# A change to a kernel

A Trainium2 kernel in raw Bass. Each change is traced through the code before it is run; then its result is given, and at the end why.

## The inputs

From the reference program:

~~~python
D_MODEL = 1024
BATCH = 1
SEQ = 512
DEPTH = 1
DEC_BATCH = 1
DEC_SEQ = 1024
PAST_LEN = 128
D_RWKV = 512
RWKV_HEAD = 64
RWKV_HEADS = D_RWKV // RWKV_HEAD
W_LORA = 32
A_LORA = 32
G_LORA = 96
GN_EPS = 64e-5
C_CONV = 512
CONV_W = 31
LN_EPS = 1e-5
N_BRANCHES = 2
N_EXPERTS = 16
D_FF_EXPERT = 1024
CAPACITY_FACTOR = 2
RMS_EPS = 1e-6
RWKV_COLS = 3 * D_RWKV + 2 * W_LORA + 2 * A_LORA + G_LORA
IN_COLS = RWKV_COLS + 2 * C_CONV + N_BRANCHES * D_MODEL
kernel_name = "hybrid_rwkv7_conformer_ec_moe_encoder"
_drawn_inputs = setup_inputs
def setup_inputs(seed: int = 0) -> dict:
    key = jax.random.key(seed)
    ks = jax.random.split(key, 32)
    L, D, E, F = DEPTH, D_MODEL, N_EXPERTS, D_FF_EXPERT
    f32 = jnp.float32
    nrm = lambda k, shape, s: jax.random.normal(k, shape, f32) * s
    return {
        "x_prompt": nrm(ks[0], (BATCH, SEQ, D), 1.0),
        "x_sample": nrm(ks[1], (DEC_BATCH, DEC_SEQ, D), 1.0),
        "norm_mix": 1.0 + nrm(ks[2], (L, D), 0.05),
        "w_in": nrm(ks[3], (L, D, IN_COLS), D ** -0.5),
        "shift_mu_prev": jax.random.uniform(ks[4], (L, RWKV_COLS), f32, 0.0, 0.5),
        "shift_mu_next": jax.random.uniform(ks[5], (L, RWKV_COLS), f32, 0.0, 0.5),
        "decay_w0": jax.random.uniform(ks[6], (L, 2, D_RWKV), f32, -5.0, -1.0),
        "decay_up": nrm(ks[7], (L, 2, W_LORA, D_RWKV), 0.1),
        "iclr_a0": nrm(ks[8], (L, 2, D_RWKV), 0.1),
        "iclr_up": nrm(ks[9], (L, 2, A_LORA, D_RWKV), 0.1),
        "gate_up": nrm(ks[10], (L, G_LORA, D_RWKV), G_LORA ** -0.5),
        "k_k": 0.85 + nrm(ks[11], (L, D_RWKV), 0.05),
        "k_a": 1.0 + nrm(ks[12], (L, D_RWKV), 0.05),
        "r_k": nrm(ks[13], (L, RWKV_HEADS, RWKV_HEAD), 0.1),
        "lnx_w": 1.0 + nrm(ks[14], (L, D_RWKV), 0.05),
        "lnx_b": nrm(ks[15], (L, D_RWKV), 0.02),
        "w_o_rwkv": nrm(ks[16], (L, D_RWKV, D), D_RWKV ** -0.5),
        "dw_kernel": nrm(ks[17], (L, CONV_W, C_CONV), CONV_W ** -0.5),
        "dw_bias": nrm(ks[18], (L, C_CONV), 0.02),
        "conv_ln_w": 1.0 + nrm(ks[19], (L, C_CONV), 0.05),
        "conv_ln_b": nrm(ks[20], (L, C_CONV), 0.02),
        "w_o_conv": nrm(ks[21], (L, C_CONV, D), C_CONV ** -0.5),
        "w_out": nrm(ks[22], (L, D, D), D ** -0.5),
        "norm_ffn": 1.0 + nrm(ks[23], (L, D), 0.05),
        "router_w": nrm(ks[24], (L, D, E), D ** -0.5),
        "router_b": nrm(ks[25], (L, E), 0.01),
        "exp_w_gate": nrm(ks[26], (L, E, D, F), D ** -0.5),
        "exp_w_up": nrm(ks[27], (L, E, D, F), D ** -0.5),
        "exp_w_down": nrm(ks[28], (L, E, F, D), F ** -0.5),
        "norm_final": 1.0 + nrm(ks[29], (D,), 0.05),
    }
def setup_inputs(seed=0):
    import zlib
    import numpy as np
    out = dict(_drawn_inputs(seed))
    spreads = {}
    factors = {'decay_up': 4.592,
     'iclr_a0': 3.725,
     'k_k': 3.644,
     'k_a': 2.898,
     'lnx_w': 3.434,
     'lnx_b': 7.835,
     'dw_bias': 4.051,
     'conv_ln_b': 5.72,
     'router_b': 25.484,
     'conv_ln_w': 3.485,
     'norm_ffn': 2.703}
    for name, (base, spread) in spreads.items():
        noise = np.random.default_rng([zlib.crc32(name.encode()), seed]).standard_normal(out[name].shape)
        drawn = base * np.exp(spread * noise) if base else spread * noise
        out[name] = __import__('jax').numpy.asarray(drawn.astype(out[name].dtype))
    for name, factor in factors.items():
        out[name] = (out[name] * factor).astype(out[name].dtype)
    return out
~~~

## The kernel

This version passes the check below. Parts that the changes do not touch are left out, as marked.

~~~python
import numpy as np
import concourse.bass as bass
from concourse import mybir
from contextlib import ExitStack
F32 = mybir.dt.float32
U32 = mybir.dt.uint32
F32R = mybir.dt.float32r
ALU = mybir.AluOpType
ACT = mybir.ActivationFunctionType
AXIS = mybir.AxisListType
P = 128
D = 1024
KD = D // P
T_PROMPT, T_SAMPLE = 512, 1024
T = T_PROMPT + T_SAMPLE
BLK = 512
NB = T // BLK
DR = 512
HEADS, HD = 8, 64
HP = DR // P
LORA = 32
GLORA = 96
RWKV_COLS = 3 * DR + 4 * LORA + GLORA
CC = 512
CT = CC // P
TAPS = 31
PAD = TAPS // 2
E = 16
FF = 1024
CAP = [2 * T_PROMPT // E, 2 * T_SAMPLE // E]
CH = 64
NCH = T // CH
# ... lines 33 to 59 left out
def constants():
    c = np.zeros((P, N_CON_ALL), np.float32)
    def put(name, value, at=0):
# ... lines 63 to 70 left out
    for d in range(2):
        after = t[:, None] > t[None, :] if d == 0 else t[:, None] < t[None, :]
# ... lines 73 to 75 left out
        keep = np.ones((P, NCH))
        keep[:, T_PROMPT // CH - 1 if d == 0 else T_PROMPT // CH] = 0
        put("keep", keep, d * NCH)
    for n, b in enumerate((16, 32)):
        row, col = t[:, None] // b, t[None, :] // b
# ... lines 81 to 91 left out
        self.eng, self.sem, self.base, self.n = eng, sem, 0, 0
# ... lines 93 to 97 left out
    def link(self, ins):
        self.count(ins)
        self.wait()
# ... lines 101 to 103 left out
        self.base, self.n, self.per = self.origin + i * per, 0, per
# ... lines 105 to 107 left out
def repeat(eng, times, step, last=None):
# ... lines 109 to 113 left out
def allocate(nc, ctx, g):
    g.sb = lambda name, shape, dt=F32: ctx.enter_context(nc.sbuf_tensor(name, shape, dt))
# ... lines 116 to 119 left out
    def con(name, at=0, n=None, rows=slice(0, P)):
# ... lines 121 to 126 left out
    g.gates = nc.dram_tensor("gates_dram", (2 * D, T), F32).ap()
    g.conv_dram = nc.dram_tensor("conv_dram", (P, CT, T), F32).ap()
    g.sg_dram = nc.dram_tensor("sg_dram", (GLORA, T), F32).ap()
    g.features = nc.dram_tensor("features_dram", (2, NCH // 2, P, HP, 8 * CH), F32).ap()
    g.ba_tok = nc.dram_tensor("ba_tok_dram", (2, T, 2, HP, 2, CH), F32).ap()
    g.k_tok, g.y_dram = (nc.dram_tensor(f"{n}_dram", (2, T, DR), F32).ap() for n in ("k_tok", "y"))
    g.g_dram = nc.dram_tensor("g_dram", (2, NCH, HEADS * BLOCKS * PITCH), F32).ap()
# ... lines 134 to 140 stand in the diff
for _hp in range(HP):
    ORDER += [T_RKV + HP + _hp, T_RKV + 2 * HP + _hp, T_RKV + _hp, 2 * _hp + 1, 2 * _hp]
# ... lines 143 to 148 left out
    for hp, at in enumerate(GROUP_AT):
# ... lines 150 to 159 left out
        p, last = piece_at(s), piece_at(s - 1)
# ... lines 161 to 173 left out
    for i, at in enumerate(GROUP_AT):
# ... lines 175 to 180 left out
BASE = 16
# ... lines 182 to 187 left out
AHEAD, RING, LEVELS = 4, 5, 2
# ... lines 189 to 195 left out
    at = i % 2 if d == 0 else 1 - i % 2
# ... lines 197 to 218 left out
    e.masks, at = place(WORK_KEY, [P, N_CON_ALL - N_CON])
# ... lines 220 to 222 left out
    e.decay, at = place(at, [HD, 2, NCH, HP, 2])
# ... lines 224 to 226 left out
    e.GB, at = several(at, [P, BASE, BASE], 2)
    e.XB, at = several(at, [P, BASE, 2, BASE], 2)
    (e.outer, e.outer_v), at = several(at, [P, BASE, BASE], 2)
# ... lines 230 to 234 left out
    at = WORK_CIN
# ... lines 236 to 239 left out
    at = WORK_CONV
# ... lines 241 to 243 left out
def scan_front(nc, a, g):
    e = Memory()
    front_tiles(g, e)
    sem = nc.alloc_semaphore
# ... lines 248 to 255 left out
    def mk(name, at=0, n=None):
# ... lines 257 to 279 left out
    def diagonal(sp, i):
# ... lines 281 to 283 left out
        done = e.l_g_last if i == NCH - 1 else e.l_g[m % 2]
# ... lines 285 to 290 left out
    def products(pe, d, j, first, second):
        featured(pe, d, j)
        AR, KB = e.AR, e.KB
# ... lines 294 to 311 left out
    def products_c(pe, j, pair):
        AR, KB = e.AR, e.KB
# ... lines 314 to 328 left out
        for x, n, count, name, at in (((G_, 0, 2, "mask_a", 0), (M_, 1, 1, "mask_b", 0)) if d == 0 else
                                      ((RB_, 0, 1, "mask_a", 3 * HD), (M_, 1, 2, "mask_b", 2 * HD))):
# ... lines 331 to 354 left out
    def invert_first(dve, ch):
        tt = nc.vector.tensor_tensor
# ... lines 357 to 359 left out
        for q in range(BASE - 2, 0, -1):
            right = BASE - 1 - q
# ... lines 362 to 370 left out
def project(nc, a, g, block, e):
    with ExitStack() as ctx:
        sb = lambda name, shape, dt=F32: ctx.enter_context(nc.sbuf_tensor(name, shape, dt))
        sem = nc.alloc_semaphore
        h_high, h_low = sb("h_high", [P, KD, T], F32R), sb("h_low", [P, KD, T], F32R)
        w = sb("w", [P, KD * P])
        w_high = [sb(f"w_high{j}", [P, KD * P], F32R) for j in range(2)]
# ... lines 378 to 381 left out
        side, rank_rest_rows = slice(0, 2 * LORA), slice(2 * LORA, P)
# ... lines 383 to 391 left out
        AR, KB = pairs(part[11]), pairs(part[12])
# ... lines 393 to 409 left out
        up_in, w_in, w_high_done, w_split = sem("p_up_in"), sem("p_w_in"), sem("p_w_high_done"), sem("p_w_split")
# ... lines 411 to 430 left out
        tok = lambda b: slice(b * BLK, (b + 1) * BLK)
        units = small_units()
        order = sorted(units)
# ... lines 434 to 549 left out
        def _(pe):
# ... lines 551 to 595 left out
            def bonus(q, out):
# ... lines 597 to 601 left out
            def turn(p, j, out):
                done, src = ((l_a, AR[:, :, 0, :]), (v_b, KB[:, :, 1, :]), (v_k, KB[:, :, 0, :]))[j]
# ... lines 604 to 1062 left out
MIX_TILES = 2 * KD
QT = BLK // P
def scan(nc, a, g, block, e):
    with ExitStack() as ctx:
        sb = lambda name, shape, dt=F32: ctx.enter_context(nc.sbuf_tensor(name, shape, dt))
        sem = nc.alloc_semaphore
# ... lines 1069 to 1074 left out
        for tiles, name, shape, n in ((e.ALL, "all", [P, HP, 5, CH], RING), (e.PY, "py", [P, HEADS, CH], RING),
                                      (e.X0, "x0_", [P, HP, 2, CH], 2), (e.NL, "nl", [P, LEVELS, HP, CH], 2)):
# ... lines 1077 to 1085 left out
        cv, lnw, lnb, ya = g.cv, g.lnw, g.lnb, g.ya
        c_sums, c_more, c_inv = ya[0], ya[1], ya[2]
        in_fe = lambda d, s: [FE[d][s][:, q, :, :].rearrange("p x t -> p (x t)") for q in range(QT)]
        yb, vt, sq = in_fe(0, 0), in_fe(1, 0), in_fe(0, 1)
        small = sb("small", [P, 4, QT, HEADS])
        heads = lambda v: v.rearrange("p (h c) -> p h c", c=HD)
        each = lambda v: v.unsqueeze(2).to_broadcast([P, HEADS, HD])
# ... lines 1093 to 1120 left out
        def _(sp):
# ... lines 1122 to 1132 left out
            def keys(i):
                for d in DIRS:
                    if i >= 2:
                        sp.wait_ge(v_f[d], i - 1)
                    rows = slice(chunk_of(d, i) * CH, (chunk_of(d, i) + 1) * CH)
                    sp.dma_start(PRE[d][i % 2][HD:P, :, :].rearrange("p h c -> p (h c)"), g.k_tok[d, rows, :])\
                      .then_inc(l_k[d][i % 2], 16)
            def values(i):
                for d in DIRS:
                    if i >= 2:
                        sp.wait_ge(m_s[d], i - 1)
                    rows = slice(chunk_of(d, i) * CH, (chunk_of(d, i) + 1) * CH)
# ... lines 1145 to 1235 left out
        def _(pe):
# ... lines 1237 to 1266 left out
            def solve(d, i):
                pe.wait_ge(a_x[d], i * LEVELS + LEVELS)
                landed(pe, l_t, d, i, 32)
                if d == 0:
                    ahead = min(i + 1 + AHEAD, NCH)
# ... lines 1272 to 1379 left out
        def _(act):
# ... lines 1381 to 1401 left out
            def store(d, i):
                act.wait_ge(a_y[d], i + 1)
                rows = slice(chunk_of(d, i) * CH, (chunk_of(d, i) + 1) * CH)
# ... lines 1405 to 1415 left out
            def conv_silu(i):
                act.wait_ge(c_normed, i + 1)
                nc.scalar.activation(cv[:, i, :], cv[:, i, :], ACT.Silu, bias=g.v("conv_ln_b", i),
                                     scale=g.v("conv_ln_w", i))
# ... lines 1420 to 1424 left out
            def root():
                act.wait_ge(f_summed, QT)
                nc.scalar.activation(small[:, 2, :, :], small[:, 1, :, :], ACT.Sqrt, bias=g.c("eps", 1, 1),
                                     scale=1.0 / HD).then_inc(f_rooted, 1)
# ... lines 1429 to 1460 left out
        def _(pool):
# ... lines 1462 to 1464 left out
            def invert(m, half=None):
# ... lines 1466 to 1476 left out
                for q in range(BASE - 2, 0, -1):
                    right = BASE - 1 - q
# ... lines 1479 to 1525 left out
        def _(dve):
            tt = nc.vector.tensor_tensor
            ident = mk("ident_pair").unsqueeze(1).to_broadcast([P, HP, HD])
            def started():
                for d in DIRS:
                    for par, r in enumerate(ROWS):
                        keep = mk("keep", d * NCH, NCH)[r, :].unsqueeze(2).to_broadcast([HD, NCH, HP])
# ... lines 1533 to 1612 left out
            def extra(q):
# ... lines 1614 to 1688 left out
def mixing(nc, a, g):
    SLOTS = MIX_TILES * NB
    SEG = 2 * E
    with ExitStack() as ctx:
        sb = lambda name, shape, dt=F32: ctx.enter_context(nc.sbuf_tensor(name, shape, dt))
        sem = nc.alloc_semaphore
        w = [g.ahead[1][:, j * D:(j + 1) * D] for j in range(2)]
        w_high = [sb(f"x_w_high{j}", [P, D], F32R) for j in range(2)]
# ... lines 1697 to 1712 stand in the diff
        sg, gup = sb("x_sg", [GLORA, BLK]), sb("x_gup", [GLORA, DR])
        small = [sb(f"x_small{j}", [P, 4, HEADS]) for j in range(QT)]
# ... lines 1715 to 1718 left out
        rs = sb("x_rs", [P, 6, QT])
# ... lines 1720 to 1727 left out
        g_in, x0_in = [sem(f"x_g_in{j}") for j in range(3)], [sem(f"x_x0_in{j}") for j in range(3)]
        y_in, yb_in = [sem(f"x_y_in{j}") for j in range(QT)], [sem(f"x_yb_in{j}") for j in range(2)]
        sg_in, gup_in, cv_in, c_in = (sem(f"x_{n}") for n in ("sg_in", "gup_in", "cv_in", "c_in"))
        x_stored, h_stored = [sem(f"x_x_stored{j}") for j in range(2)], [sem(f"x_h_stored{j}") for j in range(2)]
        w_high_done, w_split, tiles, halves = (sem(f"x_{n}") for n in ("w_high_done", "w_split", "tiles", "halves"))
        ab_read, mixed, m_high_done, m_split, x_done = (
            sem(f"x_{n}") for n in ("ab_read", "mixed", "m_high_done", "m_split", "x_done"))
        p_sum, p_weighed, p_shifted = sem("x_p_sum"), sem("x_p_weighed"), sem("x_p_shifted")
        centred, squared, summed, rooted, normed, extra, done, gate, turned, y_high_done, y_split = (
            sem(f"x_{n}") for n in ("centred", "squared", "summed", "rooted", "normed", "extra", "done", "gate",
# ... lines 1738 to 1741 left out
        scored, lg_copied, lg_turned, x_turned, x_squared, x_copied, x_summed, x_rooted, h_done = (
            sem(f"x_{n}") for n in ("scored", "lg_copied", "lg_turned", "x_turned", "x_squared", "x_copied",
                                    "x_summed", "x_rooted", "h_done"))
        shifted, exped, weighed, aff_t, filled, picked, picked_t, kept = (
            sem(f"x_{n}") for n in ("shifted", "exped", "weighed", "aff_t", "filled", "picked", "picked_t", "kept"))
# ... lines 1747 to 1757 stand in the diff
        out_bank = lambda o: g.bank[o % 4]
        small_bank, turn_bank = g.bank[4], g.bank[6]
        gate_bank = lambda q: g.bank[(5, 7)[q % 2]]
        x_bank = g.banks[:, 5 * BLK:7 * BLK]
# ... lines 1762 to 1767 stand in the diff
        sum_bank, last_bank = g.bank[5], g.bank[6]
        square_at = lambda o: sq[3] if o == 0 else sq[(o - 1) % 3]
        squares_at = lambda j: (range(j - KD - 3, j - KD - 2) if KD + 3 <= j < MIX_TILES - 1 else
                                range(4, KD - 1) if j == MIX_TILES - 1 else ())
        with nc.Block() as block:
            @block.sync
            def _(sp):
                def load_w(s):
                    if s >= 2:
                        sp.wait_ge(w_split, s - 1)
                    sp.dma_start(w[s % 2], a["w_mix"][s % MIX_TILES, :, :]).then_inc(w_in[s % 2], 16)
                def load_gates(i):
# ... lines 1780 to 1787 stand in the diff
                    n, o = divmod(i, KD)
                    sp.dma_start(x0[i % 3][:], a["xT"][:, o, tok(n)]).then_inc(x0_in[i % 3], 16)
# ... lines 1790 to 1796 stand in the diff
                        sp.wait_ge(p_sum, t - 1)
                    sp.dma_start(yb[q % 2][:], g.y_dram[1, rows(n, q), :]).then_inc(yb_in[q % 2], 16)
                def load_sg(n):
                    if n >= 1:
                        sp.wait_ge(gate, QT * n)
                    sp.dma_start(sg[:], g.sg_dram[:, tok(n)]).then_inc(sg_in, 16)
                def load_ahead(n):
                    if n == 1:
                        sp.wait_ge(w_split, SLOTS)
                    sp.dma_start(g.ahead[n][:], a["ew"][0, n, :, :]).then_inc(g.w_ahead[n], 16)
                def load_cv(n):
                    sp.wait_ge(c_split, CT * n)
                    sp.dma_start(cv[:], g.conv_dram[:, :, tok(n)]).then_inc(cv_in, 16)
                def store_x(n, q):
                    sp.wait_ge(x_copied, QT * n + q + 1)
# ... lines 1812 to 1818 stand in the diff
                load_w(1)
                load_gates(0)
                load_gates(1)
                for s in range(SLOTS):
                    n, j = divmod(s, MIX_TILES)
# ... lines 1824 to 1849 left out
                for j in range(2):
                    sp.wait_ge(x_stored[j], 16 * QT * NB // 2)
                    sp.wait_ge(h_stored[j], 16 * QT * NB // 2)
            @block.gpsimd
            def _(pool):
                tt = nc.gpsimd.tensor_tensor
                def low(s):
                    pool.wait_ge(w_high_done, s + 1)
                    tt(w_low[s % 2][:], w[s % 2], w_high[s % 2][:].bitcast(F32), ALU.subtract).then_inc(w_split, 1)
                def both(n, q):
                    t = later(n, q)
                    pool.wait_ge(y_in[q], 32 * n)
                    pool.wait_ge(yb_in[q % 2], 16 * (t // 2 + 1))
                    tt(ya[q][:], ya[q][:], yb[q % 2][:], ALU.add).then_inc(p_sum, 1)
                def weigh(n, q):
                    t = later(n, q)
                    pool.wait_ge(normed, t + 1)
# ... lines 1867 to 1880 stand in the diff
                        pool.wait_ge(x_folded, o - 1)
# ... lines 1882 to 1884 left out
                pool.dma_start(norm[:], a["norms"][0:1, :].to_broadcast([P, D])).then_inc(c_in, 16)
# ... lines 1886 to 1889 left out
                for s in range(SLOTS):
                    n, j = divmod(s, MIX_TILES)
                    if s + 1 < SLOTS and by_pool(s + 1):
                        if not by_pool(s):
                            pool.wait_ge(w_split, s + 1)
# ... lines 1895 to 1902 left out
                    else:
                        for o in squares_at(j):
# ... lines 1905 to 1912 stand in the diff
                    pe.wait_ge(sg_in, 16 * (n + 1))
                    if n == 0 and q == 0:
                        pe.wait_ge(gup_in, 16)
                    if q >= 2:
                        pe.wait_ge(done, QT * n + q - 1)
                    elif n >= 2:
                        pe.wait_ge(*((x_copied, QT * (n - 1)) if q == 0 else (filled, n - 1)))
                    elif n == 1:
                        pe.wait_ge(done, QT * n - 1 + q)
                    nc.tensor.matmul(gate_bank(q)[:], sg[:, cols(q)], gup[:], start=True, stop=True).then_inc(gate, 1)
                def turn(n, q):
                    t = QT * n + q
                    pe.wait_ge(done, t + 1)
# ... lines 1926 to 1969 left out
                def turn_x(n, q):
                    pe.wait_ge(x_done, KD * (n + 1))
                    out = x_bank
                    if n == NB - 1:
                        out = end_bank(q)
                        pe.wait_ge(x_copied, QT * n + max(q - 1, 0))
                    elif q >= 1:
                        pe.wait_ge(x_copied, QT * n + q)
                    else:
                        pe.wait_ge(done, QT * (n + 2))
                        pe.wait_ge(y_split, QT * (n + 2))
                    for k in range(KD):
                        mm = nc.tensor.transpose(out[:, cols(k)], xt[:, k, cols(q)], g.c("ident"))
                    mm.then_inc(x_turned, 1)
# ... lines 1984 to 2085 left out
                n = NB - 1
                sum_squares(False)
# ... lines 2088 to 2096 stand in the diff
                def high(s):
                    act.wait_ge(w_in[s % 2], 16 * (s // 2 + 1))
                    if s >= 2:
                        act.wait_ge(tiles, s - 1)
                    nc.scalar.activation(w_high[s % 2][:], w[s % 2], ACT.Copy).then_inc(w_high_done, 1)
                def mix_high(n, j):
                    i = KD * n + j
                    act.wait_ge(mixed, i + 1)
                    if n >= 1 and j == 0:
                        act.wait_ge(tiles, MIX_TILES * n)
                    nc.scalar.activation(m_high[:, j, :], ga[i % 3][:], ACT.Copy).then_inc(m_high_done, 1)
# ... lines 2108 to 2117 left out
                def conv_silu(n):
                    for i in range(CT):
                        act.wait_ge(c_normed, later(n, i) + 1)
                        nc.scalar.activation(cv[:, i, :], cv[:, i, :], ACT.Silu, bias=g.v("conv_ln_b", i),
                                             scale=g.v("conv_ln_w", i)).then_inc(c_silu, 1)
# ... lines 2123 to 2133 left out
                def root(n, q):
                    act.wait_ge(summed, later(n, q) + 1)
                    nc.scalar.activation(small[q][:, 2, :], small[q][:, 1, :], ACT.Sqrt, bias=g.c("eps", 1, 1),
                                         scale=1.0 / HD).then_inc(rooted, 1)
# ... lines 2138 to 2161 left out
                def x_root(n, q):
                    act.wait_ge(x_squared, QT * n + q + 1)
                    nc.scalar.activation(rs[:, 1, q:q + 1], rs[:, 0, q:q + 1], ACT.Sqrt, bias=g.c("eps", 0, 1),
                                         scale=1.0 / D).then_inc(x_rooted, 1)
# ... lines 2166 to 2181 left out
                def end_copy(q):
                    t = QT * (NB - 1) + q
                    act.wait_ge(x_turned, t + 1)
                    if q < 2:
                        act.wait_ge(x_stored[q], 16 * (t // 2))
                        act.wait_ge(h_done, QT * (NB - 1))
                    nc.scalar.activation(x_at(NB - 1, q), end_bank(q), ACT.Copy).then_inc(x_copied, 1)
                def end_scale(q):
# ... lines 2190 to 2197 stand in the diff
                    nc.scalar.activation(lg[:], lg[:], ACT.Exp).then_inc(exped, 1)
                act.wait_ge(g.s_const, 32)
# ... lines 2200 to 2248 left out
                for q in range(QT):
                    end_copy(q)
# ... lines 2251 to 2256 stand in the diff
                tt, ts, stt = nc.vector.tensor_tensor, nc.vector.tensor_scalar, nc.vector.scalar_tensor_tensor
                def mix(n, j):
# ... lines 2259 to 2261 left out
                    dve.wait_ge(g_in[i % 3], 32 * (i // 3 + 1))
                    ch.count(tt(gb[i % 3][:], out_b[:], gb[i % 3][:], ALU.mult))
                    dve.wait_ge(tiles, MIX_TILES * n + j + 1)
                    tt(ga[i % 3][:], out_a[:], ga[i % 3][:], ALU.mult).then_inc(ab_read, 1)
                    ch.wait()
                    dve.wait_ge(ab_read, i + 1)
                    tt(ga[i % 3][:], ga[i % 3][:], gb[i % 3][:], ALU.add).then_inc(mixed, 1)
                def low(s):
                    dve.wait_ge(w_high_done, s + 1)
                    tt(w_low[s % 2][:], w[s % 2], w_high[s % 2][:].bitcast(F32), ALU.subtract).then_inc(w_split, 1)
                def mix_low(n, j):
                    i = KD * n + j
                    dve.wait_ge(m_high_done, i + 1)
                    tt(m_low[:, j, :], ga[i % 3][:], m_high[:, j, :].bitcast(F32), ALU.subtract).then_inc(m_split, 1)
                def add_x(n, o):
                    i = KD * n + o
                    dve.wait_ge(tiles, MIX_TILES * n + KD + o + 1)
# ... lines 2279 to 2288 left out
                def variance(n, q):
                    dve.wait_ge(squared, later(n, q) + 1)
                    nc.vector.tensor_reduce(small[q][:, 1, :], heads(sq[q]), AXIS.X, ALU.add).then_inc(summed, 1)
                def normalise(n, q):
# ... lines 2293 to 2295 left out
                    tt(heads(ya[q]), heads(ya[q]), each(small[q][:, 3, :]), ALU.mult).then_inc(normed, 1)
# ... lines 2297 to 2308 stand in the diff
                    dve.wait_ge(y_high_done, QT * n + q + 1)
# ... lines 2310 to 2321 left out
                def conv_low(n, i):
                    dve.wait_ge(c_high_done, CT * n + i + 1)
                    tt(c_low[:, i, :], cv[:, i, :], c_high[:, i, :].bitcast(F32), ALU.subtract).then_inc(c_split, 1)
# ... lines 2325 to 2383 left out
                def keep(n):
                    dve.wait_ge(picked_t, 2 - n)
                    r = slice(0, CAP[n])
                    if n == 0:
                        ts(g.pair[:], score_bank[:, E:2 * E], 2.0, g.c("pair_sum", HD, 1), ALU.mult, ALU.add)
                    nc.vector.tensor_copy(g.gate[r, n, :], score_bank[r, 0:E])
                    ts(g.index[r, n, :], score_bank[r, E:2 * E], float(T_PROMPT * n), None, ALU.add).then_inc(kept, 1)
# ... lines 2391 to 2407 left out
                for s in range(SLOTS):
# ... lines 2409 to 2453 left out
                    elif j >= KD:
                        rounds = range(3 * (j - KD), min(3 * (j - KD) + 3, CAP[1] // 8))
# ... lines 2456 to 2458 left out
                        if j == MIX_TILES - 2:
# ... lines 2460 to 2465 stand in the diff
                soften(n)
# ... lines 2467 to 2469 left out
                for m in range(CAP[0] // 8):
                    pick_eight(score_p, top_p, place_p, pairs, m)
# ... lines 2472 to 2477 stand in the diff
    with ExitStack() as ctx:
# ... lines 2479 to 2487 stand in the diff
        hid_parts = sb("e_hid_parts", [P, KD, 2 * SLOTS], F32R)
        fold = sb("e_fold", [CAP[0], D])
        hid = [sb(f"e_hid{j}", [P, SLOTS]) for j in range(2)]
# ... lines 2491 to 2505 stand in the diff
            sem(f"e_{n}") for n in ("down_done", "scaled", "added", "weights_ready", "folded", "joined"))
        FT = FF // P
        NT, LAST = T // P, E - 1
        x_out = [w[t // 2][:, (t % 2) * D:(t % 2 + 1) * D] for t in range(NT)]
        norm, junk = sb("e_norm", [P, D]), sb("e_junk", [P, D])
# ... lines 2511 to 2513 left out
        squared, rooted, inverted, normed = (sem(f"e_{n}") for n in ("squared", "rooted", "inverted", "normed"))
        merged, row_squared, row_rooted, row_inverted, row_normed = (
            sem(f"e_{n}") for n in ("merged", "row_squared", "row_rooted", "row_inverted", "row_normed"))
        def upcoming(e, n):
            return (e, n) if n < UNITS else (e + 1, n - UNITS)
        with nc.Block() as block:
            @block.sync
            def _(sp):
                def load(e):
                    for n in range(UNITS):
# ... lines 2524 to 2527 left out
                        if isinstance(e, int) and e == 0 and n == 2:
                            sp.wait_ge(fetched, 32)
                        sp.dma_start(w[n % RING][:], a["ew"][e, n, :, :]).then_inc(w_in[n % RING], 16)
                repeat(sp, E, load)
                sp.dma_start(norm[:], a["norms"][1:2, :].to_broadcast([P, D])).then_inc(norm_in, 16)
                sp.wait_ge(added, LAST * 32)
                for t in range(NT):
                    if t % 2 == 0:
                        sp.wait_ge(w_split, LAST * UNITS + RING + t // 2 + 1)
# ... lines 2537 to 2543 left out
            def _(pool):
                def fetch(e):
                    apart(pool, g, rows_ready, e + 1)
# ... lines 2547 to 2553 stand in the diff
                    for n in range(2):
                        pool.indirect_dma_start(g.xacc, bass.IndirectOffsetOnAxis(ap=put[n][:], axis=0), ye[n][:],
                                                None, compute_op=ALU.add).then_inc(added, 16)
                    apart(pool, g, added, e * 32 + 32)
                def rows_out():
                    pool.wait_ge(turned, 4 * E)
                    pool.wait_ge(weights_ready, E)
                    for n in range(2):
                        pool.indirect_dma_start(xe[n][0:CAP[n], :], None, g.xacc,
                                                bass.IndirectOffsetOnAxis(ap=last_row[n][:], axis=0))\
                          .then_inc(gathered, 16)
                    pool.wait_ge(stored, 16 * NT)
                    for n in (1, 0):
# ... lines 2567 to 2573 stand in the diff
                rows_out()
            @block.tensor
            def _(pe):
                def product(out, left, right, first, last):
                    nc.tensor.matmul(out, left[0], right[0], start=first, stop=False)
                    nc.tensor.matmul(out, left[0], right[1], start=False, stop=False)
                    return nc.tensor.matmul(out, left[1], right[0], start=False, stop=last)
                def turn(e, q):
# ... lines 2582 to 2590 left out
                    nc.tensor.transpose(both, tokens_p[:, q * P:(q + 1) * P], g.c("ident")).then_inc(turned, 1)
# ... lines 2592 to 2650 left out
            def _(act):
                def weights_high(e, n):
                    act.wait_ge(w_in[n % RING], e * 32 + (16 * (n // RING) + 16))
                    if n >= RING:
                        act.wait_ge(up_done, e * FT + 2 * ((n - RING) // 2) + 2)
                    elif n < 2:
                        act.wait_ge(up_done, e * FT)
                    elif not isinstance(e, int) or e > 0:
                        act.wait_ge(down_done, e * FT + (2 * n - 10))
                    nc.scalar.activation(w_high[n % RING][:], w[n % RING][:], ACT.Copy).then_inc(w_high_done, 1)
# ... lines 2661 to 2680 left out
                def root(lo, hi):
                    act.wait_ge(squared, hi)
                    nc.scalar.activation(stats[:, lo:hi, 1], stats[:, lo:hi, 0], ACT.Sqrt, bias=g.c("eps", 0, 1),
                                         scale=1.0 / D).then_inc(rooted, 1)
                def row_root(n):
# ... lines 2686 to 2690 left out
                    nc.scalar.activation(stats[r, t, 1:2], stats[r, t, 0:1], ACT.Sqrt, bias=g.c("eps", 0, 1, rows=r),
                                         scale=1.0 / D).then_inc(row_rooted, 1)
                def expert(e, more=True):
# ... lines 2694 to 2719 left out
                    if more:
# ... lines 2721 to 2725 left out
                        for n in range(2, RING):
                            weights_high(e + 1, n)
                    fold_low(e)
# ... lines 2729 to 2736 stand in the diff
                    weights_high(0, n)
                repeat(act, E, expert, lambda e: expert(e, False))
            @block.vector
            def _(dve):
                tt = nc.vector.tensor_tensor
# ... lines 2742 to 2748 stand in the diff
                      .then_inc(w_split, 1)
                def hidden_low(e, f):
                    dve.wait_ge(hid_high_done, e * FT + (f + 1))
                    for lo, hi, to in ((0, CAP[1], SLOTS + CAP[0]), (CAP[1], SLOTS, SLOTS)):
# ... lines 2753 to 2755 left out
                def tokens_low(e, q):
                    dve.wait_ge(x_high, e * 4 + (q + 1))
                    part = lambda low: xt[:, q::KD // 2, low, :]
                    tt(part(1), g.bank[4 + q][:, 0:2 * SLOTS].rearrange("p (k c) -> p k c", k=2),
                       part(0).bitcast(F32), ALU.subtract)\
                      .then_inc(x_split, 1)
                def scale(e):
# ... lines 2763 to 2794 left out
                def row_normalise(n):
                    r, t = slice(0, CAP[n]), NT + n
# ... lines 2797 to 2799 left out
                    nc.vector.scalar_tensor_tensor(ye[n][:], ye[n][:], stats[r, t, 2:3], norm[r, :], ALU.mult, ALU.mult)\
                        .then_inc(row_normed, 1)
                def finish(e):
                    dve.wait_ge(added, e * 32)
                    nc.vector.tensor_copy(own_row[:], g.index[0:CAP[0], 0, bass.ds(e, 1)])
                    for n in range(2):
                        ins = nc.vector.tensor_copy(wt[n][:], g.gate[0:CAP[n], n, bass.ds(e, 1)])
                    ins.then_inc(weights_ready, 1)
                    dve.wait_ge(norm_in, 16)
                    for t in range(9):
# ... lines 2810 to 2814 left out
                    for half in range(2):
                        c = slice(half * BLK, (half + 1) * BLK)
                        tt(ye[0][:, c], g.bank[half][0:CAP[0], :], fold[:, c], ALU.add).then_inc(joined, 1)
# ... lines 2818 to 2823 left out
                def expert(e, more=True):
# ... lines 2825 to 2841 left out
                    if more:
# ... lines 2843 to 2848 left out
                        for n in range(2, RING):
                            weights_low(e + 1, n)
                    if more:
# ... lines 2852 to 2858 stand in the diff
                    tokens_low(0, q)
                for n in range(2, RING):
                    weights_low(0, n)
                repeat(dve, E, expert, lambda e: expert(e, False))
def encoder(nc, a):
# ... lines 2864 to 2867 left out
    with ExitStack() as ctx:
        allocate(nc, ctx, g)
        with ExitStack() as mix:
            keep = lambda name, shape: ctx.enter_context(nc.sbuf_tensor(name, shape, F32))
            g.ends = keep("ends", [P, 2, HP, NCH])
            g.bonus = keep("bonus", [P, T // P, HEADS])
# ... lines 2874 to 2879 stand in the diff
                g.ya = [share(f"ya{j}", [P, DR]) for j in range(QT)]
            sems = nc.snapshot_sems()
            with ExitStack() as begin, nc.Block() as block:
                with ExitStack() as rates:
                    sb = lambda name, shape: rates.enter_context(nc.sbuf_tensor(name, shape, F32R))
# ... lines 2885 to 2887 left out
                g.work = begin.enter_context(nc.sbuf_tensor("work", [P, N_WORK], F32))
                e = scan_front(nc, a, g)
                project(nc, a, g, block, e)
                share_tiles()
                scan(nc, a, g, block, e)
# ... lines 2893 to 2898 stand in the diff
def laid_out(inputs):
    f = lambda name: np.asarray(inputs[name])
    x = np.concatenate([f("x_prompt")[0], f("x_sample")[0]], 0)
    col = lambda v, n: v.reshape(n, P).T
# ... lines 2903 to 2953 left out
~~~

## The check

Each version is built for the chip and then run in the instruction-level simulator with its race detector on. The run must end, and the outputs must be finite and agree with the reference within bounds. A version can fail by a data race, a semaphore race, a deadlock, NaN or inf, wrong values, a read of memory that it has not written, or a refusal by the build. The simulator fills memory that was never written with NaN and refuses most reads of bytes that still belong to an earlier tile.

## Change 1, to the kernel above

~~~diff
--- before.py
+++ after.py
@@ -134,7 +134,8 @@
     g.x_dram = nc.dram_tensor("x_dram", (NCH // 2, P, 2 * BASE * BASE), F32).ap()
     g.v_tok = nc.dram_tensor("v_tok_dram", (T, DR), F32).ap()
     g.xacc = nc.dram_tensor("xacc_dram", (T, D), F32).ap()
-    g.h2 = nc.dram_tensor("h2_dram", (T, D), F32).ap()
+    g.h2 = nc.dram_tensor("h2_dram", (T_PROMPT, D), F32).ap()
+    g.h2_far = nc.dram_tensor("h2_far_dram", (T_SAMPLE, D), F32).ap()
     g.s_const = ctx.enter_context(nc.semaphore("s_const"))
     g.passed = ctx.enter_context(nc.semaphore("s_passed"))
 ORDER = [T_LORA, T_LORA + 1]
@@ -1697,16 +1698,17 @@
         w_low = [sb(f"x_w_low{j}", [P, D], F32R) for j in range(2)]
         m_high, m_low = sb("x_m_high", [P, KD, BLK], F32R), sb("x_m_low", [P, KD, BLK], F32R)
         y_high, y_low = sb("x_y_high", [P, HP, BLK], F32R), sb("x_y_low", [P, HP, BLK], F32R)
-        c_high, c_low = sb("x_c_high", [P, CT, BLK], F32R), sb("x_c_low", [P, CT, BLK], F32R)
+        c_high, c_low = g.first_high[:].rearrange("p (i t) -> p i t", t=BLK), sb("x_c_low", [P, CT, BLK], F32R)
         xt = sb("x_xt", [P, KD, BLK])
-        ga = [sb(f"x_ga{j}", [P, BLK]) for j in range(3)]
-        gb = [sb(f"x_gb{j}", [P, BLK]) for j in range(3)]
+        gates_in = sb("x_gates_in", [P, 6 * BLK])
+        ga = [gates_in[:, j * BLK:(j + 1) * BLK] for j in range(3)]
+        gb = [gates_in[:, (3 + j) * BLK:(4 + j) * BLK] for j in range(3)]
         x0 = [sb(f"x_x0{j}", [P, BLK]) for j in range(3)]
         cv, cinv = g.cv, sb("x_cinv", [P, BLK])
         sq = [sb(f"x_sq{i}", [P, BLK]) for i in range(CT)]
         ya, lnw, lnb = g.ya, g.lnw, g.lnb
         yb = [sb(f"x_yb{j}", [P, DR]) for j in range(2)]
-        vt = [sb(f"x_vt{j}", [P, DR]) for j in range(QT)]
+        vt = [g.tokens[j // 2][:, (j % 2) * DR:(j % 2 + 1) * DR] for j in range(QT)]
         x = [sb(f"x_x{j}", [P, D]) for j in range(2)]
         h = [sb(f"x_h{j}", [P, D]) for j in range(2)]
         norm = sb("x_norm", [P, D])
@@ -1747,11 +1749,13 @@
         inverted, x_scaled = sem("x_inverted"), sem("x_x_scaled")
         x_tile_squared, x_folded, x_table = sem("x_x_tile_squared"), sem("x_x_folded"), sem("x_x_table")
         junk = sb("x_junk", [P, 1])
+        far_row = sem("x_far_row")
         rw_done, dve_step = sem("x_rw_done"), sem("x_dve_step")
         tok = lambda n: slice(MIX_ORDER[n] * BLK, (MIX_ORDER[n] + 1) * BLK)
         rows = lambda n, q: slice(MIX_ORDER[n] * BLK + q * P, MIX_ORDER[n] * BLK + (q + 1) * P)
         cols = lambda q: slice(q * P, (q + 1) * P)
         heads = lambda v: v[:].rearrange("p (h c) -> p h c", c=HD)
+        value_heads = lambda q: vt[q].rearrange("p (h c) -> p h c", c=HD)
         each = lambda v: v.unsqueeze(2).to_broadcast([P, HEADS, HD])
         gates = g.gates.rearrange("(s k p) t -> s k p t", s=2, p=P)
         ab_bank = lambda j: (g.bank[2 * (j % 2)], g.bank[2 * (j % 2) + 1])
@@ -1762,6 +1766,9 @@
         score_bank = g.bank[7]
         spare = cv[:].rearrange("p i t -> p (i t)")
         x_at = lambda n, q: x[q % 2][:] if n < NB - 1 or q < 2 else spare[:, (q - 2) * D:(q - 1) * D]
+        h_rows = lambda n, q: (g.h2[rows(n, q), :] if n == NB - 1 else
+                               g.h2_far[rows(n, q).start - T_PROMPT:rows(n, q).stop - T_PROMPT, :])
+        h_at = lambda n, q: h[q % 2][:] if n < NB - 1 or q < 2 else gates_in[:, (q - 2) * D:(q - 1) * D]
         later = lambda n, q: QT * (n - 1) + q
         by_pool = lambda s: s >= SLOTS - KD + 1
         end_bank = lambda q: g.banks[:, (q % 2) * 2 * BLK:(q % 2 + 1) * 2 * BLK]
@@ -1780,8 +1787,8 @@
                     if i >= 3:
                         sp.wait_ge(m_split, i - 2)
                     n, j = divmod(i, KD)
-                    sp.dma_start(ga[i % 3][:], gates[0, j, :, tok(n)]).then_inc(g_in[i % 3], 16)
-                    sp.dma_start(gb[i % 3][:], gates[1, j, :, tok(n)]).then_inc(g_in[i % 3], 16)
+                    sp.dma_start(ga[i % 3], gates[0, j, :, tok(n)]).then_inc(g_in[i % 3], 16)
+                    sp.dma_start(gb[i % 3], gates[1, j, :, tok(n)]).then_inc(g_in[i % 3], 16)
                 def load_x0(i):
                     if i >= 3:
                         sp.wait_ge(x_done, i - 2)
@@ -1790,7 +1797,7 @@
                 def load_y(n, q):
                     sp.wait_ge(turned, later(n, q) + 1)
                     sp.dma_start(ya[q][:], g.y_dram[0, rows(n, q), :]).then_inc(y_in[q], 16)
-                    sp.dma_start(vt[q][:], g.v_tok[rows(n, q), :]).then_inc(y_in[q], 16)
+                    sp.dma_start(vt[q], g.v_tok[rows(n, q), :]).then_inc(y_in[q], 16)
                 def load_yb(n, q):
                     t = later(n, q)
                     if t >= 2:
@@ -1812,7 +1819,7 @@
                     sp.dma_start(g.xacc[rows(n, q), :], x_at(n, q)).then_inc(x_stored[q % 2], 16)
                 def store_h(n, q):
                     sp.wait_ge(h_done, QT * n + q + 1)
-                    sp.dma_start(g.h2[rows(n, q), :], h[q % 2][:]).then_inc(h_stored[q % 2], 16)
+                    sp.dma_start(h_rows(n, q), h_at(n, q)).then_inc(h_stored[q % 2], 16)
                 load_sg(0)
                 sp.dma_start(gup[:], a["gate_up"]).then_inc(gup_in, 16)
                 load_w(0)
@@ -1867,14 +1874,27 @@
                     tt(ya[q][:], ya[q][:], lnw[:], ALU.mult).then_inc(p_weighed, 1)
                 def shift_extra(n, q):
                     pool.wait_ge(extra, later(n, q) + 1)
-                    tt(vt[q][:], vt[q][:], lnb[:], ALU.add).then_inc(p_shifted, 1)
+                    tt(vt[q], vt[q], lnb[:], ALU.add).then_inc(p_shifted, 1)
                 def conv_low(n, i):
                     pool.wait_ge(c_high_done, CT * n + i + 1)
                     tt(c_low[:, i, :], cv[:, i, :], c_high[:, i, :].bitcast(F32), ALU.subtract).then_inc(c_split, 1)
                 def x_norm(n, q):
                     t = QT * n + q
                     pool.wait_ge(x_scaled, q + 1)
-                    tt(h[q % 2][:], h[q % 2][:], norm[:], ALU.mult).then_inc(h_done, 1)
+                    tt(h_at(n, q), h_at(n, q), norm[:], ALU.mult).then_inc(h_done, 1)
+                def fetch_far():
+                    pool.wait_ge(far_row, 1)
+                    pool.wait_ge(done, QT * NB)
+                    for j in range(2):
+                        pool.wait_ge(h_stored[j], 16 * QT * (NB - 1) // 2)
+                    pool.indirect_dma_start(g.tokens[1][:], None, g.h2_far, bass.IndirectOffsetOnAxis(ap=g.row[1][:], axis=0))\
+                      .then_inc(g.fetched, 16)
+                def fetch_near():
+                    pool.wait_ge(g.rows_ready, 1)
+                    for j in range(2):
+                        pool.wait_ge(h_stored[j], 16 * QT * NB // 2)
+                    pool.indirect_dma_start(g.tokens[0][:, 0:D // 2], None, g.h2.rearrange("t (x c) -> (t x) c", x=2),
+                                            bass.IndirectOffsetOnAxis(ap=g.row[0][:], axis=0)).then_inc(g.fetched, 16)
                 def fold_square(o):
                     pool.wait_ge(x_tile_squared, o + 1)
                     if o >= 2:
@@ -1905,8 +1925,10 @@
                             if o >= 1:
                                 fold_square(o)
                 pool.wait_ge(c_in, 48)
+                fetch_far()
                 for q in range(QT):
                     x_norm(NB - 1, q)
+                fetch_near()
             @block.tensor
             def _(pe):
                 def gate_up(n, q):
@@ -2088,9 +2110,11 @@
                 logits(n, 1)
                 sum_squares(True)
                 turn_logits(n)
-                for q in range(QT):
-                    turn_x(n, q)
+                turn_x(n, 0)
+                turn_x(n, 1)
                 turn_aff(n)
+                turn_x(n, 2)
+                turn_x(n, 3)
                 turn_picks(0, top_p, first_p)
             @block.scalar
             def _(act):
@@ -2190,8 +2214,11 @@
                     t = QT * (NB - 1) + q
                     act.wait_ge(x_copied, t + 1)
                     act.wait_ge(inverted, QT * (NB - 1) + 1)
-                    act.wait_ge(h_stored[q % 2], 16 * (t // 2))
-                    nc.scalar.activation(h[q % 2][:], x_at(NB - 1, q), ACT.Copy, scale=rs[:, 2, q:q + 1])\
+                    if q < 2:
+                        act.wait_ge(h_stored[q], 16 * (t // 2))
+                    else:
+                        act.wait_ge(m_split, KD * NB)
+                    nc.scalar.activation(h_at(NB - 1, q), x_at(NB - 1, q), ACT.Copy, scale=rs[:, 2, q:q + 1])\
                       .then_inc(x_scaled, 1)
                 def exponent(n):
                     act.wait_ge(shifted, n + 1)
@@ -2251,6 +2278,9 @@
                     if q >= 1:
                         end_scale(q - 1)
                 end_scale(QT - 1)
+                act.wait_ge(g.w_ahead[0], 16)
+                act.wait_ge(tiles, MIX_TILES * (NB - 1) + KD)
+                nc.scalar.activation(g.first_high[:], g.ahead[0][:], ACT.Copy).then_inc(g.w_high_done, 1)
             @block.vector
             def _(dve):
                 ch = Chain(dve, dve_step)
@@ -2297,12 +2327,12 @@
                 def add_bonus(n, q):
                     at = QT * MIX_ORDER[n] + q
                     dve.wait_ge(y_in[q], 32 * n)
-                    tt(heads(vt[q]), heads(vt[q]), each(g.bonus[:, at, :]), ALU.mult).then_inc(extra, 1)
+                    tt(value_heads(q), value_heads(q), each(g.bonus[:, at, :]), ALU.mult).then_inc(extra, 1)
                 def finish(n, q):
                     if n >= 1:
                         dve.wait_ge(p_weighed, later(n, q) + 1)
                         dve.wait_ge(p_shifted, later(n, q) + 1)
-                        ch.link(tt(ya[q][:], ya[q][:], vt[q][:], ALU.add))
+                        ch.link(tt(ya[q][:], ya[q][:], vt[q], ALU.add))
                     dve.wait_ge(gate, QT * n + q + 1)
                     tt(ya[q][:], gate_bank(q)[:], ya[q][:], ALU.mult).then_inc(done, 1)
                 def y_rest(n, q):
@@ -2460,6 +2490,8 @@
                             join(top, place, first, pick, rest, diff, tail, lead, BLK)
                         if j == MIX_TILES - 1:
                             keep(1)
+                            nc.vector.tensor_copy(g.far[:], score_bank[:, E:2 * E])
+                            nc.vector.tensor_copy(g.row[1][:], score_bank[:, E:E + 1]).then_inc(far_row, 1)
                 n = NB - 1
                 add_x(n, KD - 1)
                 inverts()
@@ -2472,6 +2504,7 @@
                 join(top_p, place_p, first_p, pick_p, rest_p, diff_p, lead, tail, BLK // 2)
                 keep(0)
                 dve.wait_ge(kept, 2)
+                nc.vector.tensor_copy(g.row[0][:], g.pair[:, 0:1]).then_inc(g.rows_ready, 1)
 def experts(nc, a, g):
     SLOTS = CAP[0] + CAP[1]
     UNITS, RING = 12, 6
@@ -2479,9 +2512,9 @@
         sb = lambda name, shape, dt=F32: ctx.enter_context(nc.sbuf_tensor(name, shape, dt))
         sem = nc.alloc_semaphore
         w = g.ahead + [sb(f"e_w{n}", [P, 2048]) for n in range(len(g.ahead), RING)]
-        w_high = [sb(f"e_w_high{n}", [P, 2048], F32R) for n in range(RING)]
+        w_high = [g.first_high] + [sb(f"e_w_high{n}", [P, 2048], F32R) for n in range(1, RING)]
         w_low = [sb(f"e_w_low{n}", [P, 2048], F32R) for n in range(RING)]
-        xe = [sb(f"e_x{n}", [P, D]) for n in range(2)]
+        xe = g.tokens
         tokens_p = xe[0][:, 0:D // 2]
         h2_halves = g.h2.rearrange("t (x c) -> (t x) c", x=2)
         xt = sb("e_xt", [P, KD, 2, SLOTS], F32R)
@@ -2491,15 +2524,14 @@
         sums = [sb(f"e_sums{j}", [P, 2, SLOTS]) for j in range(2)]
         act_ = [sb(f"e_act{j}", [P, SLOTS]) for j in range(2)]
         ye = [sb(f"e_y{n}", [CAP[n], D]) for n in range(2)]
-        row = [sb(f"e_row{n}", [P, 1], U32) for n in range(2)]
+        row = g.row
         own_row = sb("e_own_row", [CAP[0], 1], U32)
         last_row = [own_row, row[1]]
         put = [sb(f"e_put{n}", [CAP[n], 1], U32) for n in range(2)]
         wt = [sb(f"e_wt{n}", [CAP[n], 1]) for n in range(2)]
         w_in = g.w_ahead + [sem(f"e_w_in{n}") for n in range(len(g.ahead), RING)]
-        rows_ready, fetched, turned, x_high, x_split = (
-            sem(f"e_{n}") for n in ("rows_ready", "fetched", "turned", "x_high", "x_split"))
-        w_high_done, w_split = sem("e_w_high_done"), sem("e_w_split")
+        turned, x_high, x_split = (sem(f"e_{n}") for n in ("turned", "x_high", "x_split"))
+        rows_ready, fetched, w_high_done, w_split = g.rows_ready, g.fetched, g.w_high_done, sem("e_w_split")
         up_done, copied, summed, silu_done, hid_done, hid_high_done, hid_split = (
             sem(f"e_{n}") for n in ("up_done", "copied", "summed", "silu_done", "hid_done", "hid_high_done", "hid_split"))
         down_done, scaled, added, weights_ready, folded, joined = (
@@ -2547,7 +2579,7 @@
                     apart(pool, g, turned, 4 * e)
                     pool.indirect_dma_start(tokens_p, None, h2_halves, bass.IndirectOffsetOnAxis(ap=row[0][:], axis=0))\
                       .then_inc(fetched, 16)
-                    pool.indirect_dma_start(xe[1][:], None, g.h2, bass.IndirectOffsetOnAxis(ap=row[1][:], axis=0))\
+                    pool.indirect_dma_start(xe[1][:], None, g.h2_far, bass.IndirectOffsetOnAxis(ap=row[1][:], axis=0))\
                       .then_inc(fetched, 16)
                 def add(e):
                     apart(pool, g, scaled, 4 * e + 4)
@@ -2567,7 +2599,6 @@
                         pool.wait_ge(row_normed, 2 - n)
                         pool.indirect_dma_start(a["out"], bass.IndirectOffsetOnAxis(ap=last_row[n][:], axis=0), ye[n][:], None)\
                           .then_inc(put_out, 16)
-                fetch(0)
                 with pool.Fori(0, E - 1) as e:
                     fetch(e + 1)
                     add(e)
@@ -2729,8 +2760,7 @@
                     if not more:
                         row_root(1)
                         row_root(0)
-                for n in range(2):
-                    weights_high(0, n)
+                weights_high(0, 1)
                 for q in range(4):
                     tokens_high(0, q)
                 for n in range(2, RING):
@@ -2742,7 +2772,7 @@
                 def rows(e):
                     dve.wait_ge(fetched, e * 32)
                     nc.vector.tensor_copy(row[0][:], g.pair[:, bass.ds(e, 1)])
-                    nc.vector.tensor_copy(row[1][:], g.index[:, 1, bass.ds(e, 1)]).then_inc(rows_ready, 1)
+                    nc.vector.tensor_copy(row[1][:], g.far[:, bass.ds(e, 1)]).then_inc(rows_ready, 1)
                 def weights_low(e, n):
                     dve.wait_ge(w_high_done, e * UNITS + (n + 1))
                     tt(w_low[n % RING][:], w[n % RING][:], w_high[n % RING][:].bitcast(F32), ALU.subtract)\
@@ -2852,7 +2882,6 @@
                         scale(e)
                     else:
                         finish(e)
-                rows(0)
                 for n in range(2):
                     weights_low(0, n)
                 for q in range(4):
@@ -2874,6 +2903,7 @@
             def share_tiles():
                 g.gate = ctx.enter_context(nc.sbuf_tensor("gate", [P, 2, E], F32, side="right"))
                 g.index = ctx.enter_context(nc.sbuf_tensor("index", [P, 2, E], U32, side="right"))
+                g.far = ctx.enter_context(nc.sbuf_tensor("far", [P, E], U32, side="right"))
                 g.pair = ctx.enter_context(nc.sbuf_tensor("pair", [P, E], U32, side="right"))
                 share = lambda name, shape: mix.enter_context(nc.sbuf_tensor(name, shape, F32, side="right"))
                 g.cv, g.lnw, g.lnb = share("cv", [P, CT, BLK]), share("lnw", [P, DR]), share("lnb", [P, DR])
@@ -2893,6 +2923,11 @@
             nc.clear_and_free_semaphores(nc.allocated_since(sems))
             nc.all_engine_barrier()
             g.ahead = [keep(f"ahead{n}", [P, 2048]) for n in range(2)]
+            g.tokens = [keep(f"tokens{n}", [P, D]) for n in range(2)]
+            g.first_high = ctx.enter_context(nc.sbuf_tensor("first_high", [P, 2048], F32R))
+            g.row = [ctx.enter_context(nc.sbuf_tensor(f"row{n}", [P, 1], U32)) for n in range(2)]
+            g.rows_ready, g.fetched, g.w_high_done = (
+                ctx.enter_context(nc.semaphore(n)) for n in ("rows_ready", "fetched", "w_high_done"))
             g.w_ahead = [ctx.enter_context(nc.semaphore(f"w_ahead{n}")) for n in range(2)]
             run(mixing)
         run(experts)
~~~

### Trace

1. Hunks in order.
- `g.h2` shrinks to 512 rows and `g.h2_far` gets 1024.
- `c_high` becomes a view of `g.first_high`. `ga`/`gb` become slices of `gates_in`. `vt` becomes halves of `g.tokens`.
- New `far_row`, `value_heads`, `h_rows` and `h_at`, with load, store and pool lines rewritten to suit.
- Pool gains `fetch_far` and `fetch_near` around the last `x_norm` calls.
- PE moves `turn_aff(n)` between `turn_x(n, 1)` and `turn_x(n, 2)`.
- Act: `end_scale` gets new waits for q>=2, and a copy `ahead[0]` -> `first_high` is added.
- DVE writes `g.far`, `g.row[1]` and `g.row[0]`.
- Experts: `xe`, `row`, `w_high[0]` and three semaphores come from `g`. `fetch(0)`, `rows(0)` and `weights_high(0, 0)` go. `rows` takes `row[1]` from `g.far`.
- `encoder` allocates the new names.

2. Row ranges of h2. `h_rows` sends n = NB-1 = 2 to `g.h2`, and n = 0, 1 to `g.h2_far` minus 512. This requires the prompt block to be last in `MIX_ORDER`. Its definition is not printed, but `keep(1)` runs inside the slot loop and `keep(0)` after it, which agrees. Rows are then 0..511 and 0..1023, both in bounds.

3. `vt` on `g.tokens`. `fetch_far` writes `tokens[1]` (vt[2], vt[3]) and `fetch_near` writes 512 columns of `tokens[0]` (vt[0]). The last reader is `finish(2, q)`, ending in `.then_inc(done, 1)`, 12 in all. `pool.wait_ge(done, QT * NB)` is 12, and stands ahead of both fetches on the pool queue. Both are covered.

4. `c_high` on `first_high`. The added copy waits for `tiles` at 16*2+8 = 40, so the last block's A/B tiles are finished. Those PE products read both c_high and c_low, and c_low comes from the low-part subtraction. The source waits for `g.w_ahead[0]` at 16. The semaphore reaches 1 here; `weights_high(0, 1)` makes 2. `weights_low(0, 0)` needs 1 and `weights_low(0, 1)` needs 2. The counts agree.

5. `h_at` for q = 2, 3 covers columns 0..2047 of `gates_in`: ga[0..2] and gb[0]. `act.wait_ge(m_split, KD * NB)` is 24, the last `mix_low`. The gb reads came earlier, in `mix`. Stores read the same view after `h_done`, and the block ends with `h_stored` at 96.

6. Does the count 64 in `fetch_far` admit a later store? `h_stored[0]` receives q = 0 and 2 of n = 0, 1: 4*16 = 64. A fifth store needs `h_done` 9, made by `x_norm(2, 0)`, which follows `fetch_far` on the pool. No foreign increment can fill it. Nor does it deadlock: `end_scale(0)` already needed 64 there. `far_row` comes from DVE after `keep(1)`, whose visible wait is `picked_t`.

7. PSUM: the two new copies read `score_bank` after `kept` was incremented. Could PE write bank 7 on `kept` alone? `turn_aff` needs the weights made after `soften(n)`, and `turn_picks(0, ...)` needs `join`; both are later on DVE, a strict FIFO. The bank used by `turn_logits`, and its waits, are left out, so nothing is concluded against it.

8. Moved `turn_aff`: does it close a cycle? Act's final loop is only `end_copy`/`end_scale`, so the `exped` that `weights` needs is issued before it. PE has already given `turn_logits`. No cycle appears. `end_bank` uses banks 0-3.

9. `row[0]`: `g.pair` is written before the `index` op that raises `kept` to 2. `dve.wait_ge(kept, 2)` precedes the copy. `fetch_near` waits for `rows_ready` 1 and both stores at 96. In experts, `rows(1)` raises `rows_ready` to 2, which `fetch(1)` needs. `fetched` is 32 from the two early fetches, matching `e * 32` at e = 1.

10. Space: `tokens` adds 8 KiB and `first_high` 8 KiB. Mixing loses `c_high` 8 KiB and four `vt` of 2 KiB. Experts loses `xe` and `w_high[0]`. `far` adds 64 bytes. Little growth.

11. `row[1]` values. Before: `g.index[:, 1, e]`, where `keep` adds `float(T_PROMPT * n)` = 512, so global rows 512..1535. After: `g.far`, copied from `score_bank[:, E:2 * E]` with no addition, so 0..1023. That is right for a gather from `g.h2_far`. Who else reads `row[1]`? `last_row = [own_row, row[1]]` does.

12. Follow it to the last expert. `rows(15)` leaves far values in `row[1]`. `rows_out` gathers `xe[1]` from `g.xacc` through `last_row[1]`, and `g.xacc` still has T = 1536 global rows, written by `g.xacc[rows(n, q), :]`. A sample token 700 should read row 1212; it now reads row 700, another token. Could a visible line restore the offset? `finish` rewrites `own_row` from `g.index[0:CAP[0], 0, ...]` and the `wt` tiles, but not `row[1]`. The hidden lines of `finish` are unchanged, and the earlier kernel had no need to adjust a global index.

13. The result is then scattered to `a["out"]` through the same `last_row[1]`, after `stored` has reached 16*NT. So 128 rows at token instead of token+512 are overwritten with expert 15's term added to another row. The proper sample rows keep a value lacking expert 15. All addresses are in bounds and the data finite. `own_row` still holds prompt rows, so some far rows below 512 may coincide with them; the two output scatters have no completion wait between them, which makes an overlap race possible but dependent on the picks.

14. Weighing. The missing 512 in `last_row[1]` is certain on every schedule and spoils 128 written rows, plus those left without their term. The possible overlap of the two scatters is second, and bank 7 after `kept` third. The forecast is a finished run with finite, wrong outputs.

Verdict before the run: it gives wrong values (chance of passing: 4 in 100).

### Result

The version failed with a data race.

~~~text
RaceCondition: Single-core race (core 0)
WRITE(out) without proper synchronization with prior op WRITE(out) that updates e_put_out to 16, but this WRITE only waited on e_put_out >= 0 since its last clear or decrement (12 increments before that are not counted). Both are SDMA packets (numbered per (queue, engine) ring, over the whole run, in the order their producers registered them): prior is packet #69 on SWDGE queue 0 (qPoolDynamic) engine 4; current is packet #70 on SWDGE queue 0 (qPoolDynamic) engine 1: different SDMA engines of one queue, and nothing but a waited semaphore orders packets across engines. Remedy: wait the earlier  [cut]
Prior Instruction I-19473 :  PL DMACopy out=[dt.float32@out_set:[[1024, 1536], [1, 1024]]] in=[dt.float32@e_y1_set:[[1024, 128], [1, 1024]], dt.uint32@row1_set:[[1, 128], [1, 1]], R[Pool_last_index_19471]] queue=qPoolDynamic mode=Copy oob_is_err=True cce_op=AluOpType.bypass single_packet=False ant_dge_precooked=False  update:S[e_put_out]+=16
Current Instruction I-19477 :  PL DMACopy out=[dt.float32@out_set:[[1024, 1536], [1, 1024]]] in=[dt.float32@e_y0_set:[[1024, 64], [1, 1024]], dt.uint32@e_own_row_set:[[1, 64], [1, 1]], R[Pool_last_index_19475]] queue=qPoolDynamic mode=Copy oob_is_err=True cce_op=AluOpType.bypass single_packet=False ant_dge_precooked=False  update:S[e_put_out]+=16
~~~

## Trying a fix

Step 12 found the fault and step 13 this overlap: `row1`, holding `g.far` values below 512, makes the `e_y1` scatter hit prompt rows that the `e_y0` scatter through `own_row` also writes. A repair reloads `row[1]` from `g.index` once expert 15's gather is done.

~~~diff
--- before.py
+++ after.py
@@ -2832,4 +2832,6 @@
                 def finish(e):
                     dve.wait_ge(added, e * 32)
+                    dve.wait_ge(fetched, e * 32 + 32)
+                    nc.vector.tensor_copy(row[1][:], g.index[:, 1, bass.ds(e, 1)])
                     nc.vector.tensor_copy(own_row[:], g.index[0:CAP[0], 0, bass.ds(e, 1)])
                     for n in range(2):
~~~

Sample rows become 512..1535 again, disjoint from the prompt rows, for both the gather from `g.xacc` and the scatter to `out`. `fetched` ends at 32 + 15 * 32 = 512, which the new wait asks for, so the last `h2_far` gather has read `row[1]`. `weights_ready` follows the copy on the vector queue. No space is added. The remaining risk is a wrong value elsewhere in the change, hidden because the race ended the run before comparison. Chance of passing: 88 in 100.

The patched version passed the check.

The pass confirms that global rows in `row[1]` for the last expert remove the race and bring the outputs within bounds; the patched version was not run on a chip. The patch cures the fault and gives up no part of the change. The run does not test the new `fetched` wait alone: `tokens_low` already waits on `x_high`, which likely follows that gather. No other printed place needs the same mending.

## Why change 1 failed

The rule, also in the Trainium skill's page "DMA: Bandwidth & Descriptors", is that a waited completion semaphore orders DMAs across engines, and being on the same queue does not. `rows_out` has no such wait between its scatters; disjoint global ranges made one unnecessary before the change. A chip would be harmed too: shared rows could keep either write, and in any order the last expert's sample rows would be read and written 512 rows too low.

The trace in hindsight. Steps 11 and 12 found the cause. Step 13 described the reported pair and rightly called an overlap "dependent on the picks". Step 14 ranked it below wrong values without estimating its likelihood. The last expert picks 128 of 1024 sample tokens and 64 of 512 prompt tokens; if the picks are roughly independent, 64 * 128 / 1024 gives about 8 shared rows, so an empty intersection is very unlikely. The sizes `CAP` and the two index ranges were printed. Step 14 also left out that a race reported at the second scatter ends the run before any output is compared, so its forecast of a finished run was false.

The wrong values are a real second effect of the same lines, though no run shows them. The patched version has neither fault. Step 7's question about bank 7 was raised by neither run. The counts 64 and 96 for `h_stored`, 40 for `tiles` and 24 for `m_split` hold.

To carry over. When an index tile changes from global to local rows, follow every alias of it to each tensor it addresses, and ask whether unordered scatters relied on disjoint ranges. If they did, estimate the overlap from the counts before ranking a race below wrong values.
